# A change to a kernel

A Trainium2 kernel in Tile for eight cores. Each change is traced through the code before it is run; then its result is given, and at the end why.

## The inputs

From the reference program:

~~~python
D_MODEL = 2048
BATCH = 1
SEQ = 256
DEPTH = 1
GRID_W = 64
HEAD_DIM = 128
NA_HEADS = 4
NA_WIN_R = 8
NA_WIN_C = 16
DA_HEADS = 4
DA_QK_DIM = 64
DA_V_DIM = 2 * DA_QK_DIM
DA_BLOCK = 128
GDN_HEADS = 8
GDN_DK = 128
GDN_DV = 128
GDN_CONV = 5
GDN_CHUNK = 64
N_BRANCHES = 3
FFN_HIDDEN = (((8 * D_MODEL + 2) // 3 + 255) // 256) * 256
RMS_EPS = 1e-6
NA_W = NA_HEADS * HEAD_DIM
DA_QK_W = DA_HEADS * 2 * DA_QK_DIM
DA_V_W = DA_HEADS * DA_V_DIM
GDN_K_W = GDN_HEADS * GDN_DK
GDN_V_W = GDN_HEADS * GDN_DV
GDN_CONV_CH = 2 * GDN_K_W + GDN_V_W
IN_SIZES = (NA_W, NA_W, NA_W, DA_QK_W, DA_QK_W, DA_V_W, GDN_K_W, GDN_K_W, GDN_V_W, GDN_V_W, 2 * GDN_HEADS, 2 * GDN_HEADS)
IN_WIDTH = sum(IN_SIZES)
kernel_name = "hybrid_natten_diffattn_gdn_block"
~~~

The reference program's inputs, by name, type and shape, before any split over the cores:

~~~text
x: bfloat16 [1, 256, 2048]
c: bfloat16 [1, 2048]
ada_w: bfloat16 [1, 2048, 12288]
ada_b: bfloat16 [1, 12288]
norm1_g: bfloat16 [1, 2048]
norm2_g: bfloat16 [1, 2048]
w_in: bfloat16 [1, 2048, 7200]
gate_w: bfloat16 [1, 2048, 6144]
gate_b: bfloat16 [1, 6144]
na_qnorm_g: bfloat16 [1, 128]
na_knorm_g: bfloat16 [1, 128]
na_rpb: bfloat16 [1, 4, 15, 31]
da_qnorm_g: bfloat16 [1, 64]
da_knorm_g: bfloat16 [1, 64]
da_lambda: bfloat16 [1, 4, 64]
da_subln_g: bfloat16 [1, 128]
gdn_conv_w: bfloat16 [1, 5, 3072]
gdn_a_log: bfloat16 [1, 2, 8]
gdn_dt_bias: bfloat16 [1, 2, 8]
gdn_norm_g: bfloat16 [1, 128]
w_branch_a: bfloat16 [1, 512, 2048]
w_branch_b: bfloat16 [1, 512, 2048]
w_branch_c: bfloat16 [1, 1024, 2048]
w_out: bfloat16 [1, 2048, 2048]
ffn_w1: bfloat16 [1, 2048, 5632]
ffn_w3: bfloat16 [1, 2048, 5632]
ffn_w2: bfloat16 [1, 5632, 2048]
~~~

## The kernel

This version passes the check below. Parts that the changes do not touch are left out, as marked.

~~~python
import math
import numpy as np
import ml_dtypes
from concourse import bass, mybir
BF = mybir.dt.bfloat16
F32 = mybir.dt.float32
A = mybir.AluOpType
F = mybir.ActivationFunctionType
RG = [list(range(8))]
ALL = ("core_a", "core_b", "hbm")
EPS = 1e-6
def input_shard_spec():
    return {k: (None, None, ALL) for k in ("w_branch_a", "w_branch_b", "w_branch_c", "w_out", "ffn_w1", "ffn_w3", "ffn_w2")}
def _consts():
    bf = ml_dtypes.bfloat16
    p = np.arange(128)
    i = np.arange(256)
    ident = np.eye(128)
    up = (p[:, None] <= p[None]).astype(float)
    x_ = p[:, None] ^ p[None]
    top = np.floor(np.log2(np.maximum(x_, 1))).astype(int)
    lev = [np.where(m, top, -1.0) for m in (p[:, None] > p[None], p[:, None] < p[None])]
# ... lines 23 to 51 left out
    def __init__(self, pe):
        self.pe = pe
        self.now = 0.0
        self.chains = []
        self.fill = []
        self.done = {}
    def matmul(self, out, lhsT, rhs, **kw):
        n = 1
        for d in rhs.shape[1:]:
            n *= d
        self.now += max(n / 1950.0, 0.03)
        if kw.get("tile_position"):
            self.now += 0.01
        return self.pe.matmul(out, lhsT, rhs, **kw)
    def transpose(self, out, in_, identity):
        self.now += 0.07
        return self.pe.transpose(out, in_, identity)
    def spawn(self, gen, prio, after=0.0):
        self.chains.append([prio, len(self.chains), self.now + after, gen])
        self.chains.sort(key=lambda c: c[:2])
    def fin(self, name, after=0.0):
        self.done[name] = self.now + after
    def until(self, *names):
        while any(n not in self.done for n in names):
            yield 0.05
        t = max(self.done[n] for n in names) - self.now
        if t > 0:
            yield t
# ... lines 80 to 97 left out
def kernel(tc, ins, outs):
# ... lines 99 to 104 left out
    with tc.sbuf_pool(name="keep", bufs=1) as K, tc.sbuf_pool(name="wts", bufs=1) as W, \
            tc.psum_pool(name="ps", bufs=8) as P:
        g = {}
        def kt(name, shape, dt=BF):
            g[name] = K.tile(shape, dt, name=name)
            return g[name]
# ... lines 111 to 119 left out
        g["mgS"] = [K.tile([128, 256], BF, name=f"mgS{c}") for c in range(2)]
        g["mgG"] = [K.tile([128, 8, 256], BF, name=f"mgG{c}") for c in range(2)]
        g["x2G"] = [K.tile([128, 8, 257], BF, name=f"x2G{c}") for c in range(2)]
# ... lines 123 to 128 left out
        with tc.collective(replica_groups=RG, shared_outs=shared, sems=19) as cc:
            sems = list(cc.sems)
            def gather(dst, src, pat="R p c -> S p R c", **kw):
                s = sems.pop(0)
                inc = cc.remote_dma_broadcast_einops(dst, src, remote_sem=s, repeat=pat, **kw)
                cc.wait_inc(s, inc, acquire=[dst])
            E_ = mybir.EngineType
# ... lines 136 to 139 left out
def _body(tc, ins, outs, nc, K, W, P, gather, pids, cons, g):
    V, S, G, T, SP = nc.vector, nc.scalar, nc.gpsimd, nc.tensor, nc.sync
# ... lines 142 to 145 left out
    X = mybir.AxisListType.X
    def ps(shape, dt=F32):
        return P.tile(shape, dt, name="ps", tag="ps")
    def w8(name):
        return W.tile([128, 4608], BF, name=name, tag="w8", bufs=6)
    def wtile():
        return W.tile([128, 2816], BF, name="win", tag="win", bufs=8)
    idn = K.tile([128, 128], BF, name="idn")
    ident = idn[:]
    tri = K.tile([128, 2, 384], BF, name="tri")
    cst = K.tile([128, 512], BF, name="cst")
    TF = [tri[:, 0, 128:384], tri[:, 0, 0:256]]
    TB = [tri[:, 1, 128:384], tri[:, 1, 0:256]]
    lev = cst[:, 256:384]
    flip = cst[:, 384:512]
    vc = K.tile([16, 128], BF, name="vc")
    va = K.tile([32, 128], BF, name="va")
    vb = K.tile([8, 128], BF, name="vb")
    v2 = K.tile([16, 256], BF, name="v2")
    typ = K.tile([128, 8], F32, name="typ")
    mty = K.tile([128, 128], BF, name="mty")
    amask = K.tile([128, 2, 256], BF, name="amask")
    rpbt = K.tile([128, 256], BF, name="rpbt")
    row = K.tile([1, 260], BF, name="row")
    rowb = K.tile([128, 260], F32, name="rowb")
    lamt = rowb[:, 0:256].rearrange("p (a b c) -> p a b c", a=2, b=2)
    alog, dtb = rowb[:, 256:258], rowb[:, 258:260]
    xo = K.tile([128, 2, 256], BF, name="xo")
    epsT = K.tile([128, 1], F32, name="epsT")
    scr = K.tile([1, 4], F32, name="scr")
# ... lines 176 to 182 left out
    for t_ in (va, vb, v2):
        V.memset(t_[:], 0.0)
    S.dma_start(out=ident, in_=cons["idn"][:, :])
    S.dma_start(out=vc[:], in_=ins["c"][0].rearrange("(a b) -> a b", a=16))
    S.dma_start(out=v2[0:6, :], in_=ins["ada_b"][0].rearrange("(s c) -> s c", s=6)[:, ds(pida, 256, 0, 256)])
    S.dma_start(out=va[0:16, :], in_=ins["norm1_g"][0].rearrange("(a b) -> a b", a=16))
# ... lines 189 to 191 left out
    G.dma_start(out=w4s[:], in_=win[ds(pidg, 256, 0, 256), 7168:7200].rearrange("(k p) c -> p k c", p=128))
    for s_ in range(3):
        G.dma_start(out=va[16 + 5 * s_:21 + 5 * s_, :], in_=ins["gdn_conv_w"][0][:, ds(pidg, 128, 1024 * s_, 128)])
    G.dma_start(out=row[:, 0:256], in_=ins["da_lambda"][0].rearrange("a b -> (a b)").unsqueeze(0))
    G.dma_start(out=row[:, 256:258], in_=ins["gdn_a_log"][0][:, ds(pidg, 1, 0, 1)].rearrange("a b -> b a"))
    G.dma_start(out=row[:, 258:260], in_=ins["gdn_dt_bias"][0][:, ds(pidg, 1, 0, 1)].rearrange("a b -> b a"))
    G.dma_start(out=v2[6:9, :], in_=ins["gate_b"][0].rearrange("(s c) -> s c", s=3)[:, ds(pidg, 256, 0, 256)])
    G.dma_start(out=v2[9:10, :], in_=ins["norm2_g"][0:1, ds(pidg, 256, 0, 256)])
    gather(w4[:], w4s[:], "R p k c -> S p R k c")
    G.dma_start(out=typ[:], in_=cons["typ"][ds(pidg, 1, 0, 1), :, :].rearrange("a p c -> p (a c)"))
    G.dma_start(out=vb[0:1, :], in_=ins["gdn_norm_g"][0:1, :])
    G.dma_start(out=vb[1:2, :], in_=ins["na_qnorm_g"][0:1, :])
    G.dma_start(out=vb[2:3, :], in_=ins["na_knorm_g"][0:1, :])
    for h_ in range(2):
        G.dma_start(out=vb[3:4, 64 * h_:64 * h_ + 64], in_=ins["da_qnorm_g"][0:1, :])
        G.dma_start(out=vb[4:5, 64 * h_:64 * h_ + 64], in_=ins["da_knorm_g"][0:1, :])
    G.dma_start(out=vb[5:6, :], in_=ins["da_subln_g"][0:1, :])
    def late_smalls():
        G.dma_start(out=amask[:].rearrange("p a b -> p (a b)"), in_=cons["amask"][ds(pidg, 1, 0, 1), :, :].rearrange("a p c -> p (a c)"))
        for h_ in range(2):
            src = bass.AP(ins["na_rpb"], (pidg % 4) * 465 + (7 - h_) * 31 - 110, [[1, 64], [1, 256]])
            G.dma_start(out=rpbt[64 * h_:64 * h_ + 64, :], in_=src)
    flight = []
    sync_dep = mybir.DependencyInfo(mybir.DependencyClass.Sync, mybir.DependencyReason.DATA)
    def ld(out, in_):
        i_ = SP.dma_start(out=out, in_=in_)
        if len(flight) >= 6:
            tc.add_manual_dep(i_.ins, flight[-6].ins.name, sync_dep, reason="bounds the loads in flight")
        flight.append(i_)
    ada = kt_view(ins["ada_w"][0])
    gk = kt_view(ins["gate_w"][0])
# ... lines 223 to 225 left out
    PM = ((0, 3), (3, 6), (6, 9), (9, 12), (12, 14), (14, 16))
    def load_cols(name, src, pieces=P3):
        t = w8(name)
        v = t[:, 0:4096].rearrange("p (k c) -> p k c", k=16)
        for a, b in pieces:
            ld(v[:, a:b, :], src(a, b))
        return v
    load_ada = lambda sec, pieces=P3: load_cols(f"ada{sec}", lambda a, b: ada[:, a:b, ds(pid, 256, 2048 * sec, 256)], pieces)
    load_gate = lambda br, pieces=P3: load_cols(f"gate{br}", lambda a, b: gk[:, a:b, ds(pid, 256, 2048 * br, 256)], pieces)
    def load_win(colf, pieces=P3):
        v = wtile()[:, 0:2048].rearrange("p (k c) -> p k c", k=16)
        for a, b in pieces:
            ld(v[:, a:b, :], wk[:, a:b, bass.ds(colf, 128)])
        return v
    xin = ins["x"][0].rearrange("(t p) c -> p t c", p=128)
    x = [wtile()[:, 0:2048] for _ in range(2)]
    for t_ in range(2):
# ... lines 243 to 245 left out
    ada_sc1 = load_ada(1)
    acol = lambda off: pid * 128 + (pid // 4) * 1024 + off
    w_g = [load_gate(0, P2)]
    w_k = load_win(pid * 128 + 4096)
    def w2at(r_, j):
        s_, n = divmod(r_, 3)
        return w2t[s_][:, 5 * n + j, :] if j < 5 else w2t[2][:, 10 + r_, :]
    def sig3(dst, tmp):
        S.activation(tmp, tmp, F.Exp, scale=-1.0)
        S.activation(tmp, tmp, F.Ln, bias=1.0)
        S.activation(dst, tmp, F.Exp, scale=-1.0)
    cT = ps([128, 16], BF)
    T.transpose(cT[:], vc[:], ident[0:16, 0:16])
    cc_ = K.tile([128, 16], F32, name="cc_")
    V.tensor_scalar(cc_[:], cT[:], -40.0, None, A.max)
    csg = K.tile([128, 16], F32, name="csg")
    cx = K.tile([128, 16], F32, name="cx")
    V.tensor_copy(cx[:], cc_[:])
    sig3(csg[:], cx[:])
    csil = K.tile([128, 16], BF, name="csil")
    V.tensor_tensor(csil[:], csg[:], cc_[:], A.mult)
    ssx = K.tile([128, 4], F32, name="ssx")
    rsx = K.tile([128, 2], F32, name="rsx")
# ... lines 269 to 273 left out
    S.activation(junk[:, 1, 1024:2048], x[1][:, 1024:2048], F.Square, accum_out=ssx[:, 2:3])
    V.tensor_tensor(ssx[:, 3:4], ssx[:, 1:2], ssx[:, 2:3], A.add)
    S.activation(rsx[:, 1:2], ssx[:, 3:4], F.Ln, bias=epsT[:], scale=1.0 / 2048)
    S.activation(rsx[:, 1:2], rsx[:, 1:2], F.Exp, scale=-0.5)
    dg = [K.tile([128, 128], BF, name=f"dg{t_}") for t_ in range(2)]
    for t_ in range(2):
        V.tensor_scalar(dg[t_][:], ident, rsx[:, t_:t_ + 1], None, A.mult)
    def xtrans(t_):
        for k4 in range(4):
            pt = ps([128, 4, 128])
            for j in range(4):
                T.matmul(pt[:, j, :], x[t_][:, (4 * k4 + j) * 128:(4 * k4 + j + 1) * 128], dg[t_][:], start=True, stop=True)
            (S.copy if k4 % 2 else V.tensor_copy)(hT[:, 4 * k4:4 * k4 + 4, 128 * t_:128 * t_ + 128], pt[:])
    for t_ in range(2):
        V.tensor_copy(xo[:, t_, :], x[t_][:, ds(pidv, 256, 0, 256)])
# ... lines 289 to 291 left out
    for j in range(2):
        T.transpose(v2T[:, j, :], v2[:, 128 * j:128 * j + 128], ident[0:16, 0:16])
    vv2 = K.tile([128, 2, 16], F32, name="vv2")
    V.tensor_copy(vv2[:], v2T[:])
    vaT = ps([128, 32], BF)
    T.transpose(vaT[:], va[:], ident[0:32, 0:32])
    vva = K.tile([128, 32], F32, name="vva")
    V.tensor_copy(vva[:], vaT[:])
    prow = ps([128, 260])
    T.matmul(prow[:], tri[0:1, 0, 256:384], row[:], start=True, stop=True)
    V.tensor_copy(rowb[:], prow[:])
    def ada_cols(wts, out_ps, o0):
        for j in range(2):
            for k in range(16):
                T.matmul(out_ps[:, o0 + j:o0 + j + 1], wts[:, k, 128 * j:128 * j + 128], csil[:, k:k + 1], start=k == 0, stop=k == 15)
    modS, modG = g["modS"], g["modG"]
    for n, wt in enumerate((ada_sh1, ada_sc1)):
        mp = [ps([128, 1]) for _ in range(2)]
        for k in range(16):
            for j in range(2):
                T.matmul(mp[j][:], wt[:, k, 128 * j:128 * j + 128], csil[:, k:k + 1], start=k == 0, stop=k == 15)
        for j in range(2):
            V.tensor_tensor(modS[:, 2 * n + j:2 * n + j + 1], mp[j][:], vv2[:, j, n:n + 1], A.add)
    SP.dma_start(out=scr[:], in_=modS[0:1, :])
    vbT = ps([128, 8], BF)
    T.transpose(vbT[:], vb[:], ident[0:8, 0:8])
    warm = ps([128, 512])
    for _ in range(8):
        T.matmul(warm[:], ident, x[0][:, 0:512], start=True, stop=True)
    gather(modG[:], modS[:])
    w_q = load_win(pid * 128 + 3072)
# ... lines 323 to 335 left out
    ada_gt1 = load_ada(2, PM)
    w_o = load_cols("wout", lambda a, b: kt_view(ins["w_out"][0])[:, a:b, :], PM)
    w1v, w3v = kt_view(ins["ffn_w1"][0]), kt_view(ins["ffn_w3"][0])
    w13 = {}
    w13t = {}
    def load_w13(ks, lo, hi):
        for k in ks:
            if k not in w13t:
                w13t[k] = wtile()[:].rearrange("p (a w c) -> p a w c", a=2, w=2)
            v = w13t[k]
            for w_, src in enumerate((w1v, w3v)):
                ld(v[:, :, w_, lo:hi], src[:, k:k + 3:2, lo:hi])
            for a in range(2):
                w13[k + 2 * a] = v[:, a]
    load_w13((0, 4, 8), 0, 384)
    ada_sc2 = load_ada(4, PM)
    ada_sh2 = load_ada(3, PM)
    scb = K.tile([1, 8], BF, name="scb")
    def loads_after(t_):
        SP.dma_start(out=scb[:], in_=t_[0:1, 0:8])
    def loads_mid():
        loads_after(g["mgS"][1])
        load_w13((12, 1), 0, 384)
    w2 = ins["ffn_w2"][0].rearrange("(r h) c -> r h c", r=8)
    w2t = []
    def loads_end(t_):
        loads_after(t_)
        load_w13((5, 9, 13), 0, 384)
        load_w13((0, 4, 8, 12, 1, 5, 9, 13), 384, 704)
        gt2 = None
        for s_, rs in enumerate(((0, 1, 2), (3, 4, 5), (6, 7))):
            if s_ == 2:
                gt2 = load_ada(5, PM)
            t = w8(f"w2_{s_}")
            v = t[:].rearrange("p (k c) -> p k c", c=256)
            for n, r_ in enumerate(rs):
                for a, b in ((0, 3), (3, 5)):
                    ld(v[:, 5 * n + a:5 * n + b, :], w2[r_, 128 * a:128 * b, :].rearrange("(j p) c -> p j c", p=128))
            if s_ == 2:
                for q_ in range(4):
                    ld(v[:, 10 + q_, :], w2[:, 640 + 16 * q_:656 + 16 * q_, :])
            w2t.append(v)
        return gt2
    late_smalls()
    g1s = K.tile([128, 8, 2], F32, name="g1s")
    V.scalar_tensor_tensor(g1s[:], modG[:, :, 2:4], 1.0, vva[:, 0:16].rearrange("p (a b) -> p a b", b=2), A.add, A.mult)
    for k in range(16):
        sc_, sh_ = g1s[:, k // 2, k % 2:k % 2 + 1], modG[:, k // 2, k % 2:k % 2 + 1]
        if k % 3 == 2:
            S.activation(hT[:, k, :], hT[:, k, :], F.Identity, bias=sh_, scale=sc_)
        else:
            V.tensor_scalar(hT[:, k, :], hT[:, k, :], sc_, sh_, A.mult, A.add)
    vvb = K.tile([128, 8], F32, name="vvb")
    V.tensor_copy(vvb[:], vbT[:])
    gains = K.tile([128, 4], F32, name="gains")
    gt_ = K.tile([128, 2], F32, name="gt_")
    V.tensor_scalar(gt_[:], vvb[:, 3:5], typ[:, 1:2], None, A.mult)
    V.scalar_tensor_tensor(gt_[:], vvb[:, 1:3], typ[:, 0:1], gt_[:], A.mult, A.add)
    V.tensor_scalar(gains[:, 0:2], typ[:, 2:4], gt_[:, 0:1], None, A.mult)
    V.tensor_copy(gains[:, 2:3], gt_[:, 1:2])
    V.scalar_tensor_tensor(gains[:, 3:4], vvb[:, 5:6], typ[:, 1:2], typ[:, 0:1], A.mult, A.add)
    le = K.tile([128, 2], F32, name="le")
    lpr = K.tile([128, 2, 64], F32, name="lpr")
    V.tensor_tensor(lpr[:], lamt[:, :, 0, :], lamt[:, :, 1, :], A.mult)
    V.tensor_reduce(le[:], lpr[:], X, A.add)
    S.activation(le[:], le[:], F.Exp)
    cf = K.tile([128, 2], F32, name="cf")
    V.memset(cf[:], 1.0)
    V.tensor_tensor(cf[:, 1:2], le[:, 1:2], le[:, 0:1], A.subtract)
    V.scalar_tensor_tensor(cf[:, 1:2], cf[:, 1:2], -0.2, typ[:, 1:2], A.add, A.mult)
    with tc.sbuf_pool(name="early", bufs=1) as E:
        _mix(tc, nc, E, K, ps, hT, sig3, gather, g, locals())
    def late_part():
        with tc.sbuf_pool(name="late", bufs=1, reuse_waits="tile") as L:
            mix = L.tile([128, 16, 128], BF, name="mix")
            mgG, x2G, gG, fG = (g[n] for n in ("mgG", "x2G", "gG", "fG"))
            gS = [L.tile([128, 256], BF, name=f"gS{j}") for j in range(6)]
            fS = [L.tile([128, 256], BF, name=f"fS{t}") for t in range(2)]
            x2S = [L.tile([128, 257], BF, name=f"x2S{c}") for c in range(2)]
            mp2 = ps([128, 8])
            mod2 = K.tile([128, 4, 2], F32, name="mod2")
            pxo = ps([128, 2, 256])
            for ct in range(2):
                for t_ in range(2):
                    T.matmul(pxo[:, ct, 128 * t_:128 * t_ + 128], xo[:, t_, 128 * ct:128 * ct + 128], ident, start=True, stop=True)
            xrT = L.tile([128, 2, 256], F32, name="xrT")
            S.copy(xrT[:], pxo[:])
            ada_cols(ada_gt1, mp2, 0)
            ada_cols(ada_sc2, mp2, 2)
            for n, sec in enumerate((2, 4)):
                V.tensor_tensor(mod2[:, n, :], mp2[:, 2 * n:2 * n + 2], vv2[:, :, sec], A.add)
            s2g = K.tile([128, 2], F32, name="s2g")
            V.scalar_tensor_tensor(s2g[:], mod2[:, 1, :], 1.0, vv2[:, :, 9], A.add, A.mult)
            gs = K.tile([128, 2], F32, name="gs")
            V.tensor_tensor(gs[:], s2g[:], mod2[:, 0, :], A.mult)
            xrs = L.tile([128, 2, 256], F32, name="xrs")
            for ct in range(2):
                S.activation(xrs[:, ct, :], xrT[:, ct, :], F.Copy, scale=s2g[:, ct:ct + 1])
            onc = L.tile([128, 1], BF, name="onc")
            V.memset(onc[:], 1.0)
            on8 = L.tile([8, 128], F32, name="on8")
            V.memset(on8[:], 1.0 / 2048)
            x2 = L.tile([128, 2, 256], F32, name="x2")
            pwo = [ps([128, 256]) for _ in range(2)]
            def wo(ct, kp):
                for r_ in range(8):
                    T.matmul(pwo[ct][:], w_o[:, 2 * r_ + kp, 128 * ct:128 * ct + 128], mgG[kp][:, r_, :], start=kp == 0 and r_ == 0, stop=kp == 1 and r_ == 7)
            onf = L.tile([128, 128], F32, name="onf")
            V.memset(onf[:], 0.5)
            idf = L.tile([128, 128], F32, name="idf")
            V.tensor_copy(idf[:], ident)
            x2n = L.tile([128, 2, 256], F32, name="x2n")
            wo(0, 0)
            mp3 = ps([128, 2])
            ada_cols(ada_sh2, mp3, 0)
            for ct in range(2):
                V.tensor_tensor(x2S[ct][:, 256:257], mp3[:, ct:ct + 1], vv2[:, ct, 3:4], A.add)
            sqs = []
            for ct in range(2):
                if ct:
                    wo(ct, 0)
                wo(ct, 1)
                V.scalar_tensor_tensor(x2S[ct][:, 0:256], pwo[ct][:], gs[:, ct:ct + 1], xrs[:, ct, :], A.mult, A.add)
                V.scalar_tensor_tensor(x2[:, ct, :], pwo[ct][:], mod2[:, 0, ct:ct + 1], xrT[:, ct, :], A.mult, A.add)
                gather(x2G[ct][:], x2S[ct][:])
                sq = L.tile([128, 256], BF, name=f"xsq{ct}")
                S.activation(sq[:], x2[:, ct, :], F.Square)
                sqs.append(sq)
            ada_gt2 = loads_end(x2S[0])
            ssS, ssG = g["ssS"], g["ssG"]
            def residual_sums():
                px = ps([128, 2, 256])
                pss = ps([1, 256])
                for t_ in range(2):
                    for ct in range(2):
                        T.transpose(px[:, t_, 128 * ct:128 * ct + 128], x2[:, ct, 128 * t_:128 * t_ + 128], idf[:])
                S.copy(x2n[:], px[:])
                for ct in range(2):
                    T.matmul(pss[:], onc[:], sqs[ct][:], start=ct == 0, stop=ct == 1)
                V.tensor_copy(ssS[:], pss[:])
                gather(ssG[:], ssS[:], "R p c -> S (R p) c")
            pu = {}
            rb = L.tile([128, 256], F32, name="rb")
            def rb_calc():
                prb = ps([128, 256])
                T.matmul(prb[:], on8[:], ssG[:], start=True, stop=True)
                S.activation(rb[:], prb[:], F.Ln, bias=epsT[:])
                S.activation(rb[:], rb[:], F.Exp, scale=-0.5)
                S.preload_act_table_set("exp_and_others")
            def up(u, par):
                if u not in pu:
                    pu[u] = ps([128, 257])
                for r_ in range(8):
                    k = 2 * r_ + par
                    w = w13[k][:, u % 2, 128 * (u // 2):128 * (u // 2) + 128] if u < 10 else mix[:, k, :]
                    T.matmul(pu[u][:], w, x2G[par][:, r_, :], start=par == 0 and r_ == 0, stop=par == 1 and r_ == 7)
            def glu(j):
                n = 128 if j < 5 else 64
                bh = L.tile([128, 2], F32, name="bh", bufs=2)
                b2 = L.tile([128, 1], F32, name="b2", bufs=2)
                t1 = L.tile([128, 256], F32, name="t1", bufs=2)
                t3 = L.tile([128, 256], F32, name="t3", bufs=2)
# ... lines 498 to 501 left out
                else:
                    p1 = pu[10][:]
                    p3s = L.tile([64, 257], F32, name="p3s")
                    S.copy(p3s[:], p1[64:128, :])
                    p3 = p3s[:]
                    V.tensor_tensor(t1[0:64], p1[0:64, 0:256], rb[0:64], A.mult)
                    V.tensor_copy(bh[0:64, 0:1], p1[0:64, 256:257])
                V.tensor_scalar(bh[0:n, 1:2], bh[0:n, 0:1], 0.5, None, A.mult)
                th = L.tile([128, 256], F32, name="fth", bufs=2)
                S.activation(th[0:n], t1[0:n], F.Tanh, bias=bh[0:n, 1:2], scale=0.5)
                u1 = L.tile([128, 256], F32, name="fu", bufs=2)
                S.activation(u1[0:n], t1[0:n], F.Identity, bias=bh[0:n, 0:1])
                V.tensor_tensor(t3[0:n], p3[0:n, 0:256], rb[0:n], A.mult)
                V.tensor_copy(b2[0:n], p3[0:n, 256:257])
                V.scalar_tensor_tensor(u1[0:n], th[0:n], 1.0, u1[0:n], A.add, A.mult)
                V.scalar_tensor_tensor(gS[j][0:n], t3[0:n], b2[0:n], u1[0:n], A.add, A.mult)
                if j < 5:
                    gather(gG[j], gS[j][:])
                else:
                    gather(gG[j][:, 0:4, :], gS[j][0:64], "R (q p) c -> S (R p) q c", sizes={"q": 4})
            gt2b = L.tile([128, 256], F32, name="gt2b")
            dgt = [L.tile([128, 128], F32, name=f"dgt{ct}") for ct in range(2)]
            def last_gate():
                mpg = ps([128, 2])
                ada_cols(ada_gt2, mpg, 0)
                V.tensor_tensor(mod2[:, 3, :], mpg[:], vv2[:, :, 5], A.add)
                for ct in range(2):
                    V.tensor_scalar(dgt[ct][:], idf[:], mod2[:, 3, ct:ct + 1], None, A.mult)
            def last_gate_rows():
                pgt = ps([128, 256])
                for ct in range(2):
                    T.matmul(pgt[:, 128 * ct:128 * ct + 128], onf[:], dgt[ct][:], start=True, stop=True)
                S.copy(gt2b[:], pgt[:])
            for u in range(6):
                up(u, 0)
# ... lines 537 to 559 left out
            def down(t_, lo, hi, *which):
                if (t_, lo) not in pds:
                    pds[t_, lo] = ps([128, 256])
                pd = pds[t_, lo]
                for n in which:
                    for j, r_ in parts[n]:
                        T.matmul(pd[:, lo:hi], gG[j][:, r_, 128 * t_:128 * t_ + 128], w2at(r_, j)[:, lo:hi], start=j == 0 and r_ == 0, stop=j == 5 and r_ == 3)
            def close(t_, lo, hi):
                fm = L.tile([128, 256], F32, name="fm", bufs=2)
                V.tensor_tensor(fm[:, lo:hi], pds[t_, lo][:, lo:hi], gt2b[:, lo:hi], A.mult)
                V.tensor_tensor(fS[t_][:, lo:hi], fm[:, lo:hi], x2n[:, t_, lo:hi], A.add)
                gather(fG[t_][:, :, lo:hi], fS[t_][:, lo:hi])
                if t_ == 0:
                    SP.dma_start(out=outv[0][0:64], in_=fG[0][0:64].rearrange("p r c -> p (r c)"))
# ... lines 574 to 577 left out
            down(0, 0, 256, 2, 3, 4, 5)
            close(0, 0, 256)
            down(1, 0, 192, 2, 3, 4, 5)
            close(1, 0, 192)
            down(1, 192, 256, 0, 1, 2, 3, 4, 5)
            close(1, 192, 256)
            loads_after(fS[1][:, 248:256])
            SP.dma_start(out=outv[0][64:128], in_=fG[0][64:128].rearrange("p r c -> p (r c)"))
            SP.dma_start(out=outv[1], in_=fG[1].rearrange("p r c -> p (r c)"))
    return late_part
def _mix(tc, nc, E, K, ps, hT, sig3, gather, g, env):
    V, S, G, T = nc.vector, nc.scalar, nc.gpsimd, nc.tensor
    w4, typ, mty, amask, rpbt, alog, dtb, epsT, vva, vv2, gains, cf, vvb = (
        env[k] for k in "w4 typ mty amask rpbt alog dtb epsT vva vv2 gains cf vvb".split())
    TF, TB, lev, tri, cst, flip, ident, pidv, X = (env[k] for k in "TF TB lev tri cst flip ident pidv X".split())
    w_k, w_q, w_v, w_aq, w_ak, w_av, w_z, w_g, w_br = (
        env[k] for k in "w_k w_q w_v w_aq w_ak w_av w_z w_g w_br".split())
    FL = Plan(T)
    def et(name, shape=(128, 256), dt=BF, bufs=1):
        return E.tile(list(shape), dt, name=name, tag=name, bufs=bufs)
    def projT(wt, pt):
        for k in range(16):
            T.matmul(pt, wt[:, k, :], hT[:, k, :], start=k == 0, stop=k == 15)
            yield
    ones = et("ones", (128, 128))
    V.memset(ones[:], 1.0)
    raw = [et(f"raw{s_}", (128, 260)) for s_ in range(3)]
    cd = [et(f"cd{s_}", (128, 5, 128)) for s_ in range(3)]
    for s_ in (1, 0, 2):
        V.memset(raw[s_][:], 0.0)
        for i_ in range(5):
            (V if s_ == 1 else G).tensor_scalar(cd[s_][:, i_, :], ident, vva[:, 16 + 5 * s_ + i_:17 + 5 * s_ + i_], None, A.mult)
    ngb = vv2[:, :, 6:9]
    gth = {}
    def gate(b, ct):
        pg = ps([128, 256])
        for k in range(16):
            T.matmul(pg[:], w_g[b][:, k, 128 * ct:128 * ct + 128], hT[:, k, :], start=k == 0, stop=k == 15)
            yield
        xg = et("xg", dt=F32, bufs=2)
        V.tensor_scalar(xg[:], pg[:], ngb[:, ct, b:b + 1], -40.0, A.add, A.max)
        t_ = et(f"gth{b}{ct}")
        sig3(t_[:], xg[:])
        gth[b, ct] = t_
    lgp = [ps([128, 32]) for _ in range(2)]
    g00 = gate(0, 0)
    for k in range(16):
        for c in range(2):
            T.matmul(lgp[c][:], hT[:, k, 128 * c:128 * c + 128], w4[:, k // 2, k % 2, :], start=k == 0, stop=k == 15)
        next(g00)
    pk = ps([128, 256])
    lg = et("lg", (128, 2, 4), F32)
    for c in range(2):
        V.tensor_copy(lg[:, c, :], lgp[c][:].rearrange("p (g h) -> p g h", h=8)[:, :, bass.ds(pidv, 1)].rearrange("p g h -> p (g h)"))
    lnb = et("lnb", (128, 2, 2), F32)
    bx = et("bx", (128, 2, 2), F32)
    V.tensor_scalar(bx[:], lg[:, :, 0:2], -40.0, None, A.max)
    av = et("av_", (128, 2, 2), F32)
    V.tensor_tensor(av[:], lg[:, :, 2:4], dtb.unsqueeze(1).broadcast_to([128, 2, 2]), A.add)
    aab = et("aab", (128, 2, 2), F32)
    S.activation(aab[:], av[:], F.Abs)
# ... lines 639 to 643 left out
    S.activation(bx[:], bx[:], F.Ln, bias=1.0)
    V.tensor_scalar(lnb[:], bx[:], -1.0, None, A.mult)
    sp_ = et("sp_", (128, 2, 2), F32)
    V.scalar_tensor_tensor(sp_[:], av[:], 0.0, aab[:], A.max, A.add)
    gg = et("gg", (128, 2, 2), F32)
    V.scalar_tensor_tensor(gg[:], sp_[:], -1.0, nA[:].unsqueeze(1).broadcast_to([128, 2, 2]), A.mult, A.mult)
# ... lines 650 to 653 left out
    V.tensor_copy(gB[:], ghl[:].rearrange("p c d h -> p (c d h)").unsqueeze(2).broadcast_to([128, 8, 128]))
    next(g00, None)
    for _ in projT(w_k, pk[:]):
        pass
    V.tensor_copy(raw[1][:, 2:258], pk[:])
    G.tensor_copy(tri[:, :, 128:256], cst[:, 0:256].rearrange("p (a c) -> p a c", a=2))
    G.tensor_scalar(mty[:], mty[:], typ[:, 6:7], typ[:, 7:8], A.mult, A.add)
    T = FL
    def sigsteps(dst, xc, mul=None):
        S.activation(xc, xc, F.Exp, scale=-1.0)
        yield 0.45
        S.activation(xc, xc, F.Ln, bias=1.0)
        yield 0.45
        S.activation(dst, xc, F.Exp, scale=-1.0)
    def silu(dst, src, shape=(128, 256)):
        xc = et("xc", dt=F32, bufs=2)
        xs = et("xs", dt=F32, bufs=2)
        V.tensor_scalar(xc[:], src, -40.0, None, A.max)
        yield 0.6
        S.activation(xs[:], xc[:], F.Exp, scale=-1.0)
        yield 0.45
        S.activation(xs[:], xs[:], F.Ln, bias=1.0)
        yield 0.45
        S.activation(xs[:], xs[:], F.Exp, scale=-1.0)
        yield 0.45
        V.tensor_tensor(dst, xs[:], xc[:], A.mult)
    def qproj():
        pq = ps([128, 256])
        yield from projT(w_q, pq[:])
        S.copy(raw[0][:, 2:258], pq[:])
        FL.spawn(qkpath(0, "q"), 3, 0.7)
    vn = et("vn", (128, 2, 128))
    def vproj():
        pv = ps([128, 256])
        yield from projT(w_v, pv[:])
        S.copy(raw[2][:, 2:258], pv[:])
        FL.spawn(vconv(), 3, 0.7)
    def vconv():
        pcv = ps([128, 2, 128])
        for c in range(2):
            for i_ in range(5):
                T.matmul(pcv[:, c, :], raw[2][:, i_ + 128 * c:i_ + 128 * c + 128], cd[2][:, i_, :], start=i_ == 0, stop=i_ == 4)
        yield 0.2
        yield from silu(vn[:].rearrange("p a b -> p (a b)"), pcv[:].rearrange("p a b -> p (a b)"))
        FL.fin("vn", 0.6)
    apj = {}
    def aproj(nm, w):
        p_ = ps([128, 256])
        yield from projT(w, p_[:])
        apj[nm] = et(f"ap{nm}", dt=F32)
        S.copy(apj[nm][:], p_[:])
        apj[nm + "sq"] = et(f"asq{nm}")
        S.activation(apj[nm + "sq"][:], p_[:], F.Square)
        FL.fin("a" + nm, 0.9)
    avn = et("avn", (128, 2, 128))
    def avproj():
        pav = ps([128, 2, 128])
        for c in range(2):
            for k in range(16):
                T.matmul(pav[:, c, :], hT[:, k, 128 * c:128 * c + 128], w_av[:, k, :], start=k == 0, stop=k == 15)
                if k % 2:
                    yield
        S.copy(avn[:], pav[:])
        FL.fin("av", 0.6)
    z2 = et("z2")
    def zproj():
        pz = ps([128, 256])
        yield from projT(w_z, pz[:])
        def post():
            yield from silu(z2[:], pz[:])
            FL.fin("z", 0.6)
        FL.spawn(post(), 6, 0.2)
    def gate_late(b, ct):
# ... lines 727 to 730 left out
        def post():
            xg = et("xg", dt=F32, bufs=2)
            V.tensor_scalar(xg[:], pg[:], ngb[:, ct, b:b + 1], -40.0, A.add, A.max)
            yield 0.6
            t_ = et(f"gth{b}{ct}")
            yield from sigsteps(t_[:], xg[:])
            gth[b, ct] = t_
            FL.fin(f"g{b}{ct}", 0.5)
        FL.spawn(post(), 7, 0.2)
    flipn = et("flipn", (128, 128))
    G.tensor_scalar(flipn[:], flip, typ[:, 0:1], None, A.mult)
    def rpb_window(j):
        r_ = rpbt[:, 62 * (1 - j):62 * (1 - j) + 157]
        return bass.AP(r_.tensor, r_.offset, [list(r_.ap[0]), [31, 4], [1, 64]])
    def attn():
        qm, akT = [], et("akT")
        for nm in ("q", "k"):
            yield from FL.until("a" + nm)
            spn = ps([128, 256])
            T.matmul(spn[:], mty[:], apj[nm + "sq"][:], start=True, stop=True)
            yield 0.2
            arn = et(f"rn2{nm}", dt=F32)
            S.activation(arn[:], spn[:], F.Ln, bias=epsT[:])
            yield 0.5
            S.activation(arn[:], arn[:], F.Exp, scale=-0.5)
            yield 0.5
            if nm == "k":
                V.scalar_tensor_tensor(akT[:], apj["k"][:], gains[:, 2:3], arn[:], A.mult, A.mult)
            else:
                for m in range(2):
                    o_ = et(f"aqT{m}")
# ... lines 762 to 765 left out
        def soft(t_):
# ... lines 767 to 778 left out
            t0 = et(f"pt0{t_}")
            V.tensor_scalar(t0[:], pr[:, 0, :], rc[:, 0:1], None, A.mult)
            am.append(et(f"am{t_}"))
            V.scalar_tensor_tensor(am[t_][:], pr[:, 1, :], rc[:, 1:2], t0[:], A.mult, A.add)
            FL.fin(f"am{t_}", 2.0)
        for t_ in range(2):
            p_ = ps([128, 2, 256])
            for m in range(2):
                T.matmul(p_[:, m, :], qm[m][:, 128 * t_:128 * t_ + 128], akT[:], start=True, stop=False)
                T.matmul(p_[:, m, :], flipn[:], rpb_window(t_), start=False, stop=False)
                T.matmul(p_[:, m, :], ident, amask[:, t_, :], start=False, stop=True)
            pss.append(p_)
            FL.spawn(soft(t_), 1)
# ... lines 792 to 794 left out
        for t_ in range(2):
            yield from FL.until(f"am{t_}")
            for k in range(2):
                T.transpose(ATp[t_][:, k, :], am[t_][:, 128 * k:128 * k + 128], ident)
            V.tensor_copy(at[:, :, 128 * t_:128 * t_ + 128], ATp[t_][:])
        yield 0.55
        yield from FL.until("av")
        po = ps([128, 256])
        for k in range(2):
            T.matmul(po[:], avn[:, k, :], at[:, k, :], start=k == 0, stop=k == 1)
        sq = et("sqo")
        yield 0.1
        S.activation(sq[:], po[:], F.Square, scale=128 ** -0.5)
        yield 0.5
        sp2 = ps([128, 256])
        T.matmul(sp2[:], ones[:], sq[:], start=True, stop=True)
        yield 0.2
        rn = et("rno", dt=F32)
        S.activation(rn[:], sp2[:], F.Ln, bias=epsT[:])
        yield 0.45
        S.activation(rn[:], rn[:], F.Exp, scale=-0.5)
        yield 0.4
        V.tensor_scalar(rn[:], rn[:], typ[:, 5:6], typ[:, 4:5], A.mult, A.add)
        V.scalar_tensor_tensor(g["yaS"][:], po[:], gains[:, 3:4], rn[:], A.mult, A.mult)
        gather(g["yaG"][:], g["yaS"][:])
        FL.fin("ya", 5.0)
    insts = [(0, 0), (0, 1), (1, 0), (1, 1)]
    rng = {(0, 0): (0, 256), (0, 1): (128, 256), (1, 1): (0, 256), (1, 0): (0, 128)}
    qkT = {s_: et(f"qkT{s_}") for s_ in (1, 0)}
    def qkpath(s_, name):
        pc = ps([128, 256])
        for i_ in range(5):
            T.matmul(pc[:], cd[s_][:, i_, :], raw[s_][:, i_:i_ + 256], start=i_ == 0, stop=i_ == 4)
        kk = et(f"kk{s_}")
        yield 0.2
        yield from silu(kk[:], pc[:])
        sq = et(f"sqk{s_}")
        V.tensor_tensor(sq[:], kk[:], kk[:], A.mult)
        yield 0.75
        spn = ps([128, 256])
        T.matmul(spn[:], ones[:], sq[:], start=True, stop=True)
        yield 0.2
        rn = et("rnk", dt=F32)
        S.activation(rn[:], spn[:], F.Ln, bias=epsT[:])
        yield 0.5
        S.activation(rn[:], rn[:], F.Exp, scale=-0.5)
        yield 0.5
        V.scalar_tensor_tensor(qkT[s_][:], kk[:], 1.0 if s_ else 128 ** -0.5, rn[:], A.mult, A.mult)
        FL.fin(name, 0.6)
    Ed = {}
    def decays():
        gcp = ps([128, 2, 2, 2])
        T.matmul(gcp[:, 0, 0, :], TF[0][:, 0:128], ghl[:, 0, 0, :], start=True, stop=True)
        T.matmul(gcp[:, 1, 0, :], TF[0][:, 128:256], ghl[:, 0, 0, :], start=True, stop=False)
        T.matmul(gcp[:, 1, 0, :], TF[1][:, 128:256], ghl[:, 1, 0, :], start=False, stop=True)
        T.matmul(gcp[:, 1, 1, :], TB[1][:, 128:256], ghl[:, 1, 1, :], start=True, stop=True)
        T.matmul(gcp[:, 0, 1, :], TB[1][:, 0:128], ghl[:, 1, 1, :], start=True, stop=False)
        T.matmul(gcp[:, 0, 1, :], TB[0][:, 0:128], ghl[:, 0, 1, :], start=False, stop=True)
        gcol = et("gcol", (128, 2, 2), F32)
        V.tensor_reduce(gcol[:], gcp[:], X, A.add)
        yield 0.3
        for d in range(2):
            grp = ps([128, 256])
            for n, (c, h) in enumerate(((d, 0), (d, 1), (1 - d, 0), (1 - d, 1))):
                lo, hi = rng[d, c]
                T.matmul(grp[:, lo:hi], gB[:, c * 4 + d * 2 + h, :], (TF, TB)[d][c][:, lo:hi], start=n == 0, stop=n == 3)
            yield 0.2
            for c in range(2):
                lo, hi = rng[d, c]
                ar = et("ar", dt=F32, bufs=2)
                V.tensor_scalar(ar[:, lo:hi], grp[:, lo:hi], gcol[:, c, d:d + 1], 0.0, A.subtract, A.min)
                Ed[d, c] = et(f"E{d}{c}")
# ... lines 867 to 871 left out
    AT, PT, UF = {}, {}, []
    blk = (slice(0, 64), slice(64, 128))
    def gdn():
        idc = et("idc", (128, 2, 2, 64))[:]
        for b in range(2):
            V.tensor_copy(idc[blk[b]].rearrange("p a b c -> p (a b) c"), ident[blk[b], blk[b]].unsqueeze(1).broadcast_to([64, 4, 64]))
        for d in range(2):
            UF.append(et(f"uf{d}", (128, 2, 128)))
            V.memset(UF[d][:], 0.0)
        yield from FL.until("k")
        kkp = ps([128, 2, 256])
        for c in range(2):
            T.matmul(kkp[:, c, :], qkT[1][:, 128 * c:128 * c + 128], qkT[1][:], start=True, stop=True)
        yield 0.2
        for d, c in insts:
            if c == 0:
                yield from FL.until(f"E{d}")
            lo, hi = rng[d, c]
            AT[d, c] = et(f"AT{d}{c}")
            V.tensor_tensor(AT[d, c][:, lo:hi], kkp[:, c, lo:hi], Ed[d, c][:, lo:hi], A.mult)
        yield 0.9
        TU = [idc, idc]
        for l in range(6):
            pt = ps([128, 2, 2, 64])
            for d in range(2):
                for c in range(2):
                    for b in range(2):
                        T.matmul(pt[blk[b], c, d, :], AT[d, c][blk[b], 128 * c + 64 * b:128 * c + 64 * b + 64], TU[d][blk[b], c, 0, :], start=True, stop=True, tile_position=(64 * b, 64 * b))
            yn = et("yn", (128, 2, 2, 64), bufs=2)
            V.scalar_tensor_tensor(yn[:].rearrange("p c d j -> p c (d j)"), lev.unsqueeze(1).broadcast_to([128, 2, 128]), float(l), pt[:].rearrange("p c d j -> p c (d j)"), A.is_equal, A.mult)
            yield 0.55
            nt = et("tu", (128, 2, 2, 2, 64), bufs=2)
            pn = ps([128, 2, 2, 2, 64])
            if l == 0:
# ... lines 906 to 913 left out
            if l:
                V.tensor_tensor(nt[:].rearrange("p a b c d -> p (a b c d)"), prev[:].rearrange("p a b c d -> p (a b c d)"), pn[:].rearrange("p a b c d -> p (a b c d)"), A.subtract)
            else:
                V.tensor_tensor(nt[:].rearrange("p c d h j -> p (c d) h j")[:, :, 1, :], idc[:, 0, 0:1, :].broadcast_to([128, 4, 64]), pn[:].rearrange("p c d h j -> p (c d) h j")[:, :, 1, :], A.subtract)
            prev = nt
            TU = [nt[:, :, d] for d in range(2)]
            yield 0.8
        yl = []
        for d in range(2):
# ... lines 923 to 926 left out
            y_ = et(f"yl{d}", (128, 2, 64))
            V.tensor_scalar(y_[bo], pt[bo], -1.0, None, A.mult)
            yl.append(y_)
        for d in range(2):
            for b in range(2):
                (V.tensor_copy if b else S.copy)(UF[d][blk[b], :, blk[b]], TU[d][blk[b], :, 1, :])
        yield 0.6
        for d in range(2):
            bi, bo = blk[d], blk[1 - d]
            pn = ps([128, 2, 64])
            for c in range(2):
                T.matmul(pn[bi, c, :], yl[d][bo, c, :], TU[d][bo, c, 1, :], start=True, stop=True, tile_position=(bo.start, bi.start))
            (S.copy if d else V.tensor_copy)(UF[d][bi, :, bo], pn[bi])
        yield 0.5
        yield from FL.until("vn")
        Z = {}
        order = {0: (0, 1), 1: (1, 0)}
        for step in range(2):
            rhs = {}
            for d in range(2):
                c = order[d][step]
                if step == 0:
                    rhs[d] = vn[:, c, :]
                else:
                    c0 = order[d][0]
                    pr_ = ps([128, 128])
                    T.matmul(pr_[:], AT[d, c0][:, 128 * c:128 * c + 128], Z[d, c0][:], start=True, stop=True)
                    r_ = et(f"r{d}", (128, 128))
                    V.tensor_tensor(r_[:], vn[:, c, :], pr_[:], A.subtract)
                    rhs[d] = r_[:]
            if step:
                yield 0.6
            for d in range(2):
                c = order[d][step]
                pz_ = ps([128, 128])
                T.matmul(pz_[:], UF[d][:, c, :], rhs[d], start=True, stop=True)
                Z[d, c] = et(f"Z{d}{c}", (128, 128))
                (S.copy if d else V.tensor_copy)(Z[d, c][:], pz_[:])
            yield 0.55
        yield from FL.until("pt", "z")
        pog = ps([128, 256])
        seq = [(0, 0), (1, 1), (0, 1), (1, 0)]
        for n, (d, c) in enumerate(seq):
            lo, hi = rng[d, c]
            T.matmul(pog[:, lo:hi], Z[d, c][:], PT[d, c][:, lo:hi], start=n == 0, stop=n == 3)
        yield 0.15
        sq = et("sqg")
        S.activation(sq[:], pog[:], F.Square, scale=128 ** -0.5)
        oz = et("oz", dt=F32)
        V.scalar_tensor_tensor(oz[:], pog[:], vvb[:, 0:1], z2[:], A.mult, A.mult)
        yield 0.5
        sp2 = ps([128, 256])
        T.matmul(sp2[:], ones[:], sq[:], start=True, stop=True)
        yield 0.2
        rn = et("rng", dt=F32)
        S.activation(rn[:], sp2[:], F.Ln, bias=epsT[:])
        yield 0.45
        S.activation(rn[:], rn[:], F.Exp, scale=-0.5)
        yield 0.4
        V.tensor_tensor(g["ycS"][:], oz[:], rn[:], A.mult)
        gather(g["ycG"][:], g["ycS"][:])
        FL.fin("yc", 4.5)
    def kqpath():
        yield from FL.until("k", "q", "E0", "E1")
        kqp = ps([128, 2, 256])
        for c in range(2):
            T.matmul(kqp[:, c, :], qkT[1][:, 128 * c:128 * c + 128], qkT[0][:], start=True, stop=True)
        kq = et("kq", (128, 2, 256))
        yield 0.2
        S.copy(kq[:], kqp[:])
        yield 0.7
        for d, c in insts:
# ... lines 999 to 1004 left out
    def prod(b, ct):
        pb = ps([128, 256])
        ks = ((0, 4), (4, 8), (8, 16))[b]
        for k in range(*ks):
            src = yaG[:, k, :] if k < 8 else ycG[:, k - 8, :]
            T.matmul(pb[:], w_br[:, k, 128 * ct:128 * ct + 128], src, start=k == ks[0], stop=k == ks[1] - 1)
        return pb
    mab = {}
    def merge_ab(ct):
        m = []
        yield from FL.until("ya", f"g0{ct}", f"g1{ct}")
        for b in range(2):
            pb = prod(b, ct)
            m.append(et(f"mb{b}", dt=F32, bufs=2))
            V.tensor_tensor(m[b][:], gth[b, ct][:], pb[:], A.mult)
        V.tensor_tensor(m[0][:], m[0][:], m[1][:], A.add)
        mab[ct] = m
        FL.fin(f"ab{ct}", 0.6)
    def merge_c(ct):
        yield from FL.until("yc", f"g2{ct}", *[f"ab{c}" for c in range(ct + 1)])
        m = mab[ct]
        pb = prod(2, ct)
        V.tensor_tensor(m[1][:], gth[2, ct][:], pb[:], A.mult)
        V.tensor_tensor(g["mgS"][ct][:], m[0][:], m[1][:], A.add)
        gather(g["mgG"][ct][:], g["mgS"][ct][:])
        yield 0.0
# ... lines 1031 to 1036 left out
    for ct in range(2):
# ... lines 1038 to 1045 left out
~~~

## The check

Each version is built for the chip and then run in the instruction-level simulator with its race detector on. The run must end, and the outputs must be finite and agree with the reference within bounds. A version can fail by a data race, a semaphore race, a deadlock, NaN or inf, wrong values, a read of memory that it has not written, or a refusal by the build. The simulator fills memory that was never written with NaN and refuses most reads of bytes that still belong to an earlier tile. Tile gives a tile its slot at its first write; tiles of one tag take their slots in the order in which the code first writes them, while other ready work may be reordered; a deadlock over slots is found when the kernel is built.

## Change 1, to the kernel above

~~~diff
--- before.py
+++ after.py
@@ -446,13 +446,16 @@
             V.tensor_copy(idf[:], ident)
             x2n = L.tile([128, 2, 256], F32, name="x2n")
             wo(0, 0)
-            mp3 = ps([128, 2])
-            ada_cols(ada_sh2, mp3, 0)
-            for ct in range(2):
-                V.tensor_tensor(x2S[ct][:, 256:257], mp3[:, ct:ct + 1], vv2[:, ct, 3:4], A.add)
+            mp3_ = [ps([128, 1]) for _ in range(2)]
+            def shift(ct):
+                for k in range(16):
+                    T.matmul(mp3_[ct][:], ada_sh2[:, k, 128 * ct:128 * ct + 128], csil[:, k:k + 1], start=k == 0, stop=k == 15)
+                V.tensor_tensor(x2S[ct][:, 256:257], mp3_[ct][:], vv2[:, ct, 3:4], A.add)
+            shift(0)
             sqs = []
             for ct in range(2):
                 if ct:
+                    shift(1)
                     wo(ct, 0)
                 wo(ct, 1)
                 V.scalar_tensor_tensor(x2S[ct][:, 0:256], pwo[ct][:], gs[:, ct:ct + 1], xrs[:, ct, :], A.mult, A.add)
@@ -602,11 +605,18 @@
     ones = et("ones", (128, 128))
     V.memset(ones[:], 1.0)
     raw = [et(f"raw{s_}", (128, 260)) for s_ in range(3)]
-    cd = [et(f"cd{s_}", (128, 5, 128)) for s_ in range(3)]
+    cd = et("cd", (128, 5, 128))
     for s_ in (1, 0, 2):
         V.memset(raw[s_][:], 0.0)
-        for i_ in range(5):
-            (V if s_ == 1 else G).tensor_scalar(cd[s_][:, i_, :], ident, vva[:, 16 + 5 * s_ + i_:17 + 5 * s_ + i_], None, A.mult)
+    for i_ in range(5):
+        V.tensor_scalar(cd[:, i_, :], ident, vva[:, 21 + i_:22 + i_], None, A.mult)
+    def conv(s_):
+        acc = et(f"cv{s_}", dt=F32)
+        tap = lambda i_: vva[:, 16 + 5 * s_ + i_:17 + 5 * s_ + i_]
+        G.tensor_scalar(acc[:], raw[s_][:, 0:256], tap(0), None, A.mult)
+        for i_ in range(1, 5):
+            G.scalar_tensor_tensor(acc[:], raw[s_][:, i_:i_ + 256], tap(i_), acc[:], A.mult, A.add)
+        return acc
     ngb = vv2[:, :, 6:9]
     gth = {}
     def gate(b, ct):
@@ -689,12 +699,15 @@
         S.copy(raw[2][:, 2:258], pv[:])
         FL.spawn(vconv(), 3, 0.7)
     def vconv():
-        pcv = ps([128, 2, 128])
+        acc = conv(2)
+        yield 4.5
+        vs = et("vs")
+        yield from silu(vs[:], acc[:])
+        yield 0.7
+        pvt = ps([128, 2, 128], BF)
         for c in range(2):
-            for i_ in range(5):
-                T.matmul(pcv[:, c, :], raw[2][:, i_ + 128 * c:i_ + 128 * c + 128], cd[2][:, i_, :], start=i_ == 0, stop=i_ == 4)
-        yield 0.2
-        yield from silu(vn[:].rearrange("p a b -> p (a b)"), pcv[:].rearrange("p a b -> p (a b)"))
+            T.transpose(pvt[:, c, :], vs[:, 128 * c:128 * c + 128], ident)
+        S.copy(vn[:], pvt[:])
         FL.fin("vn", 0.6)
     apj = {}
     def aproj(nm, w):
@@ -822,19 +835,23 @@
     rng = {(0, 0): (0, 256), (0, 1): (128, 256), (1, 1): (0, 256), (1, 0): (0, 128)}
     qkT = {s_: et(f"qkT{s_}") for s_ in (1, 0)}
     def qkpath(s_, name):
-        pc = ps([128, 256])
-        for i_ in range(5):
-            T.matmul(pc[:], cd[s_][:, i_, :], raw[s_][:, i_:i_ + 256], start=i_ == 0, stop=i_ == 4)
+        if s_:
+            pc = ps([128, 256])
+            for i_ in range(5):
+                T.matmul(pc[:], cd[:, i_, :], raw[s_][:, i_:i_ + 256], start=i_ == 0, stop=i_ == 4)
+        else:
+            pc = conv(0)
+            yield 4.5
         kk = et(f"kk{s_}")
         yield 0.2
         yield from silu(kk[:], pc[:])
         sq = et(f"sqk{s_}")
         V.tensor_tensor(sq[:], kk[:], kk[:], A.mult)
-        yield 0.75
+        yield 0.75 if s_ else 1.3
         spn = ps([128, 256])
         T.matmul(spn[:], ones[:], sq[:], start=True, stop=True)
         yield 0.2
-        rn = et("rnk", dt=F32)
+        rn = et(f"rnk{s_}", dt=F32)
         S.activation(rn[:], spn[:], F.Ln, bias=epsT[:])
         yield 0.5
         S.activation(rn[:], rn[:], F.Exp, scale=-0.5)
@@ -955,7 +972,7 @@
                     V.tensor_tensor(r_[:], vn[:, c, :], pr_[:], A.subtract)
                     rhs[d] = r_[:]
             if step:
-                yield 0.6
+                yield 0.9
             for d in range(2):
                 c = order[d][step]
                 pz_ = ps([128, 128])
~~~

### Trace

1. Hunks in order.
- Hunk 1 (`late_part`): the one `mp3` bank becomes two `[128, 1]` tiles `mp3_[ct]` of tag `ps`. `shift(0)` stays after `wo(0, 0)`; `shift(1)` moves into the `ct == 1` trip.
- Hunk 2 (`_mix` head): three `cd` tiles become one, for `s_ = 1`. A helper `conv(s_)` on GpSimd uses new fp32 tags `cv0` and `cv2`.
- Hunk 3 (`vconv`): five-tap matmuls become `conv(2)`, a silu into a new bf16 `vs`, two transposes into a bf16 `ps` tile, and a copy to `vn`.
- Hunk 4 (`qkpath`): `s_ = 0` uses `conv(0)`; tag `rnk` splits into `rnk0` and `rnk1`; a wait estimate changes.
- Hunk 5 (`gdn`): `yield 0.6` becomes `yield 0.9`.

2. Hunk 1, who writes column 256 before it is sent? `shift(0)` runs k = 0..15: k = 0 has start true, k = 7 neither flag, k = 15 stop true, into `mp3_[0]`. Then `x2S[0][:, 256:257]` is written with `vv2[:, 0, 3:4]`. Trip ct = 0 does `wo(0, 1)`, writes columns 0:256 and calls `gather(x2G[0][:], x2S[0][:])`. Trip ct = 1 does `shift(1)`, which writes `x2S[1][:, 256:257]`, then `wo(1, 0)`, `wo(1, 1)`, columns 0:256, gather. All 257 columns of each tile are written before its gather reads them. `csil` and `ada_sh2` are locals of `_body`, so the closure finds them. The weight slice `128 * ct:128 * ct + 128` is what `ada_cols` took with j = ct.

3. Hunk 1, can the PSUM slots lock? First writes now go `pwo[0]`, `mp3_[0]`, `mp3_[1]`, `pwo[1]`. `pwo[0]` is open until the two reads after `wo(0, 1)`. `mp3_[0]` frees after one VectorE add whose inputs do not depend on any later bank; so does `mp3_[1]`. So at most three of these are open together, and neither new tile's release needs a later `ps` tile. The six `pu` tiles of `up(u, 0)` are first written later, and `pwo[1]` frees without them. No cycle here.

4. Hunk 1, accumulation bits: a `start` clears the bits of its whole bank over the quadrants it writes, by the Trainium skill's PSUM page. Live tiles each have their own padded bank, so `shift(1)` cannot clear the bits of `pwo[0]`. The add has one PSUM input, `mp3_[ct]`; `vv2` is in SBUF. Legal.

5. Hunk 1, weight slots: could `loads_end(x2S[0])` overwrite `ada_sh2` before `shift(1)`? The call comes after the loop, so both readers of `ada_sh2` are traced before any `w2_` tile asks for a `w8` slot, and its release waits for both. `shift(1)` needs only `csil` and weights already asked for. Closed.

6. Hunk 2, the single `cd`: the taps for `s_ = 1` were `vva[:, 16 + 5 + i_]`, and now `vva[:, 21 + i_:22 + i_]`: i_ = 0 gives 21, i_ = 2 gives 23, i_ = 4 gives 25. Same columns. Remaining readers of `cd` in the printed code are `qkpath` with `s_ = 1` only. The `raw` memsets keep the order 1, 0, 2.

7. Hunk 2, `conv` by hand for s_ = 0: tap(0) is column 16, reading `raw[0][:, 0:256]`; i_ = 2 reads 2:258 with column 18; i_ = 4 reads 4:260 with column 20. For s_ = 2 the columns are 26, 28, 30; `va` has 31 rows filled by the loop (`16 + 5 * s_` to `21 + 5 * s_`), so 26..30 exist. `raw` is 260 wide, so the last read is in bounds. Columns 0:2 and 258:260 are zero from the memset, 2:258 come from `S.copy` in `qproj` or `vproj`. `acc[ch, t] = sum tap_i * raw[ch, t + i]` is what the diagonal matmul gave, channels on partitions.

8. `acc` is first written by `G.tensor_scalar`, full 256 columns, before any read of it. Is the in-place update safe? Input 1 and the output are the same elements, and each Q7 core keeps its own 16 partitions. The skill's GPSIMD page warns only where a core reads partitions that a different core wrote in the preceding instruction; that does not occur here. Successive taps are same-engine dependencies that Tile tracks.

9. Operand legality on GpSimd: `raw` is bf16 in SBUF, `tap` is fp32 in SBUF, `acc` is fp32 in SBUF; no PSUM operand. Odd starts such as `raw[s_][:, 1:257]` lie 2 bytes in, a multiple of the element size. The passing code uses pointer scalars with `G.tensor_scalar`. Whether `scalar_tensor_tensor` is accepted on this engine is not stated by the Trainium skill; no printed line uses it there. This stays an open build risk, with no line showing a refusal.

10. Hunk 3, orientation: the old `pcv[:, c, :]` had `raw` as stationary, so tokens on partitions and channels along the free axis. The new `vs` is channels by 256 tokens; `T.transpose(pvt[:, c, :], vs[:, 128 * c:128 * c + 128], ident)` gives tokens 128c..128c+127 on partitions, channels free. That matches `vn[:, c, :]` as used in `rhs[d]`. Silu is elementwise, so it may come before the transpose.

11. Hunk 3, the transpose: input, identity and output are all bf16. Each output is 128 elements with unit step, starting at byte 0 or 256, so pairs are whole words. A transpose of 2-byte elements never accumulates, so the second one clearing bits harms nothing. `S.copy(vn[:], pvt[:])` reads both halves after both writes. `FL.transpose` takes three positional arguments, which fit. `vs` is written whole by the silu before it is read.

12. Hunk 3 and 4, names for `until`: `FL.fin("vn", 0.6)` and `FL.fin(name, 0.6)` remain, so `gdn` and `kqpath` still get `vn`, `q` and `k`. The `yield` numbers are planning times only; Tile orders by data. `yield 0.75 if s_ else 1.3` yields the conditional value.

13. Shared tags with shifted timing: `xc` and `xs` have two slots, and four silus (k, q, v, z) may interleave. Suppose A and B hold both `xc` slots and C's write waits. A's remaining steps use only its own `xc` and `xs`, which A already asked for or asks for in turn. Could C get an `xs` slot before A? C's `xs` write reads `xc` of C, which waits on A or B being done; the code order of `xs` writes follows each silu's own `xc` by one yield. If equal spacing holds, A and B ask first. A different order would need the left-out `run` to step C twice before A once. The 0.6 after each `xc` is the same for all, so no such order is shown.

14. PSUM in the mix: `pcv` and one `pc` are gone, `pvt` is added and frees after one copy with no later bank needed. Pressure falls. The `rnk` split removes a one-slot sharing between the two paths; both `spn` tiles free after one Ln.

15. Space in pool E: removed 2 × 1280 = 2560 bytes; added 2 × 1024 for `cv0`, `cv2`, 512 for `vs`, 1024 for the second `rnk`: 3584. Growth is 1024 bytes; the total cannot be formed because parts are left out.

16. Hunk 5 changes a planning delay alone. Values: taps are now fp32 instead of bf16 diagonals, and `vs` rounds to bf16 where `vn` did, so no precision is lost.

17. Weighing: no certain fault was found. The riskiest new access is the GpSimd in-place chain feeding `vs`, closed for values by `G.tensor_scalar(acc[:], raw[s_][:, 0:256], tap(0), None, A.mult)` as first writer and by the transposes restoring the layout. What remains is a build refusal of the new GpSimd instruction, the 1 KiB of space, or a slot cycle in interleavings not printed. The forecast is that the version passes.

Verdict before the run: it passes the check (chance of passing: 83 in 100).

### Result

The version was refused by the build.

~~~text
ValueError: I-730: Engine Pool is invalid for TensorScalarPtr instruction. Must be DVE. A scalar_tensor_tensor runs only on the Vector engine (DVE), and the compiler refuses the program. Use nc.vector.scalar_tensor_tensor
~~~

## Trying a fix

Step 9 left this open as a build risk: the refused TensorScalarPtr on engine Pool is `G.scalar_tensor_tensor` in `conv`, an added line that runs four times for each of `conv(0)` and `conv(2)`. The message admits this instruction on DVE only. A repair must supply taps 1 to 4 on an engine that accepts them. `V.scalar_tensor_tensor` needs no product tile, unlike a GpSimd multiply and add. No other printed `G` line uses this instruction.

~~~diff
--- before.py
+++ after.py
@@ -616,5 +616,5 @@
         G.tensor_scalar(acc[:], raw[s_][:, 0:256], tap(0), None, A.mult)
         for i_ in range(1, 5):
-            G.scalar_tensor_tensor(acc[:], raw[s_][:, i_:i_ + 256], tap(i_), acc[:], A.mult, A.add)
+            V.scalar_tensor_tensor(acc[:], raw[s_][:, i_:i_ + 256], tap(i_), acc[:], A.mult, A.add)
         return acc
     ngb = vv2[:, :, 6:9]
~~~

The four later taps become a VectorE form that the passing code already uses with an fp32 pointer scalar. The first tap stays on GpSimd and both convolutions stay off TensorE. Tile orders the VectorE reads of `acc` after the GpSimd write. All operands start at partition 0, and no tile is added. Still untested are the 1024 bytes of growth in pool E and the slot order under the new interleaving; the try should pass. Chance of passing: 85 in 100.

The patched version passed the check.

The run confirms that the build accepts `conv` with taps 1 to 4 on VectorE, and that the version passes the check; the patched version was not run on a chip. The patch cures the fault. It gives up most of the move to GpSimd: only the first tap of each convolution stays there, and the other eight instructions now share VectorE's queue. The 1024 bytes of growth in pool E fit.

## Why change 1 failed

The rule is one of engine and instruction kind: a `scalar_tensor_tensor` may be issued on the Vector engine only, whatever its shapes, dtypes or addresses. It comes from the build's message. Before the change these convolutions were matmuls with the diagonal tiles `cd`, and the compute printed through `G` was `tensor_scalar` and `tensor_copy`, so no printed line paired the instruction with Pool.

On a chip. The build refuses this version, so no program exists and nothing reaches a chip.

The trace in hindsight. Step 9 reached the exact place and let it go as "an open build risk, with no line showing a refusal." Step 17 named the refusal again among what remained, yet the forecast stayed a pass at 83 in 100. The printed code gave a sign: every `scalar_tensor_tensor` printed in the kernel before the change is issued through `V`. That pattern is a warning, not a proof.

Three smaller statements of the trace need mending, and none of them bears on the refusal. Step 3 says that at most three of its banks are open together. Nothing printed keeps `pwo[1]` from its first write while `pwo[0]` is open and both adds out of `mp3_` are pending, so four may be open; its finding of no cycle does not need the bound. Step 7 says that the loop fills 31 rows of `va`, but it fills the 15 rows 16 to 30, and another load fills rows 0 to 15. Step 7 also puts the channels of the old result on the partitions, which is right for `s_ = 0` but not for `s_ = 2`, as step 10 shows.

Step 12 calls the `yield` numbers planning times only. They are also what a generator hands to the planner between its steps, so they can move the order in which the code first writes the tiles of a shared tag, and Tile keeps that order. Step 13 could not settle this order because `run` is left out. That no slot cycle arises rests on the passing run.

The tap columns of step 7 and steps 10 and 11, on the layout and the transposes, hold in the patched version too.

To carry over. When a change moves arithmetic to Pool, check each instruction kind against that engine: `scalar_tensor_tensor` is refused there and must go on the Vector engine, while `tensor_scalar` with a pointer scalar built on Pool in this case.
